# A change to a kernel

A Trainium2 kernel in raw Bass. Each change is traced through the code before it is run; then its result is given, and at the end why.

## The inputs

From the reference program:

~~~python
D_MODEL = 1024
BATCH = 1
SEQ = 1024
DEPTH = 1
DEC_BATCH = 8
DEC_SEQ = 1
PAST_LEN = 8192
PAGE_SIZE = 128
MIX_WIDTH = D_MODEL
SSM_WIDTH = MIX_WIDTH // 2
CONV_WIDTH = MIX_WIDTH - SSM_WIDTH
SSM_GROUP = 16
N_SSM_GROUPS = SSM_WIDTH // SSM_GROUP
SSM_STATE = 64
CONV_K = 3
CONV_HEADS = 8
D_FF = 2816
IN_PROJ_WIDTH = SSM_WIDTH + 3 * CONV_WIDTH
EPS = 1e-6
DT_MIN = 1e-3
DT_MAX = 1e-1
kernel_name = "hymba_s5_shortconv_macaron_step"
~~~

The reference program's inputs, by name, type and shape:

~~~text
x_prompt: float32 [1, 1024, 1024]
x_sample: float32 [8, 1, 1024]
state_ssm_re: float32 [1, 8, 32, 64]
state_ssm_im: float32 [1, 8, 32, 64]
state_conv: float32 [1, 8, 2, 512]
ffn1_norm: float32 [1, 1024]
ffn1_w_gate: float32 [1, 1024, 2816]
ffn1_w_up: float32 [1, 1024, 2816]
ffn1_w_down: float32 [1, 2816, 1024]
mix_norm: float32 [1, 1024]
w_in: float32 [1, 1024, 2048]
ssm_lambda_re: float32 [1, 32, 64]
ssm_lambda_im: float32 [1, 32, 64]
ssm_log_dt: float32 [1, 32]
ssm_b_re: float32 [1, 32, 64, 16]
ssm_b_im: float32 [1, 32, 64, 16]
ssm_c_re: float32 [1, 32, 16, 64]
ssm_c_im: float32 [1, 32, 16, 64]
ssm_d: float32 [1, 512]
ssm_w_glu: float32 [1, 512, 512]
ssm_b_glu: float32 [1, 512]
conv_w: float32 [1, 3, 512]
w_out: float32 [1, 1024, 1024]
ffn2_norm: float32 [1, 1024]
ffn2_w_gate: float32 [1, 1024, 2816]
ffn2_w_up: float32 [1, 1024, 2816]
ffn2_w_down: float32 [1, 2816, 1024]
final_norm: float32 [1024]
~~~

## The kernel

This version passes the check below. Parts that the changes do not touch are left out, as marked.

~~~python
from contextlib import ExitStack
import numpy as np
import concourse.bass as bass
from concourse import mybir
F32 = mybir.dt.float32
F32R = mybir.dt.float32r
ALU = mybir.AluOpType
ACT = mybir.ActivationFunctionType
P = 128
D = 1024
DC = D // P
SEQ = 1024
DEC = 8
S8 = 8
NK = SEQ // S8
NT = SEQ + DEC
TB = 3
TW = NT // TB
QW = TW // 4
NPAIR = TB * DC // 2
XN = TB * DC
# ... lines 22 to 28 left out
NS = 64
# ... lines 30 to 40 left out
        self.slot, self.before = slot, before
# ... lines 42 to 45 left out
def plan():
    units, used, weights, loaded = {}, [0, 0], {}, [0, 0, 0]
    def weigh(name, slot, times=1):
        weights[name] = (slot, loaded[slot])
        loaded[slot] += times
    def add(name, slot, weighted=False, times=1, weights_in=None):
        units[name] = Unit(slot, used[slot])
# ... lines 53 to 59 left out
    for j, slot in enumerate((2, 1, 0, 1)):
# ... lines 61 to 92 left out
TILES = TB * DC
# ... lines 94 to 100 left out
PASSES = 2 * PAIRS2
A11, A12, A21, A22, S1, S2, S3, S4 = range(8)
B13, B23, B11, B21, B22, T1, T2, T3, T4 = range(9)
PRODUCTS = {"V1a": (A11, B13, "v", True, False), "V1b": (A12, B23, "v", False, True),
# ... lines 105 to 109 left out
SUMS = ["U2", "C11", "U3", "C22", "U4", "C12", "C21"]
ORDER = ["V1a", "V1b", "M1", "M2", "M6", "M5", "M7", "V2a", "M3", "M4", "V2b"]
PLAIN = [(0, 0, "v"), (1, 0, "y"), (0, 1, "x"), (1, 1, "v"), (0, 2, "y"), (1, 2, "x")]
PLAIN_X = [(B13, B23), (B11, B21), (T2, B22)]
PLAIN_ORDER = [(n + i, half) for n in (0, 2, 4) for half in range(2) for i in range(2)]
BLOCKS = [(0, 0), (0, 1), (1, 2), (0, 2), (1, 1), (1, 0)]
PLAIN_BLOCKS = [block[:2] for block in PLAIN]
HI_ORDER = [A11, A12, S1, S2, S3, A21, S4, A22]
PLAIN_HI = [A11, A12, A21, A22]
# ... lines 119 to 152 stand in the diff
        return stack.enter_context(nc.sbuf_tensor(name, shape, dt))
    def sem(name):
        return ctx.enter_context(nc.semaphore(name))
    def dram(name, shape):
        return nc.dram_tensor(name, shape, F32, kind="Internal").ap()
    with ctx:
        HT = sb("HT", [P, DC, NT])
        st = ExitStack()
        XHX = sb("XHX", [P, 3, 4, TW], F32R, st)
        st2 = ExitStack()
# ... lines 163 to 172 left out
        S = sb("S", [P, NT])
# ... lines 174 to 185 left out
        AP8 = sb("AP8", [P, S8, 3, GP])
        DT = sb("DT", [32, GP])
        DM = sb("DM", [32, C16])
        st = ExitStack()
        XD = sb("XD", [DEC, D], F32, st)
        JUNK = sb("JUNK", [P, D], F32, st)
        st.close()
        WT = sb("WT", [P, GP, 2, P], F32, st)
        st.close()
        T2RAW = sb("T2RAW", [P, 4, TW], F32, st)
        sb("over_HH", [P, 2 * NT - 4 * TW], F32, st)
        st2 = ExitStack()
        B12 = sb("B12", [P, 4, TW], F32, st2)
        st2.close()
        HR = sb("HR", [P, 2, NT], F32, st)
        st.close()
        HH = sb("HH", [P, 2, NT], F32R)
        HL = sb("HL", [P, 2, NT], F32R)
        st = ExitStack()
        PROD = sb("PROD", [P, 2, GP, C16], F32, st)
        st.close()
# ... lines 207 to 210 left out
        st2 = ExitStack()
# ... lines 212 to 217 left out
        st = ExitStack()
# ... lines 219 to 226 left out
        AST = [sb(f"AST{n}", [P, 512], F32, st) for n in range(2)]
        st.close()
        SQ = sb("SQ", [P, NT])
        st = ExitStack()
# ... lines 231 to 244 left out
        st2 = ExitStack()
# ... lines 246 to 251 left out
        st = ExitStack()
# ... lines 253 to 256 left out
        st2 = ExitStack()
# ... lines 258 to 274 left out
        st.close()
        OUT = sb("OUT", [P, 4, D], F32, st)
        st.close()
        UH, UL, UR = [None] * 8, [None] * 8, [None] * 8
        def low(name):
            nest = ExitStack()
            lo = sb(name + "_lo", [P, 512], F32R, nest)
            nest.close()
            return lo, sb(name + "_raw", [P, 512], F32, st)
        def unit_slot(k):
            UH[k] = sb(f"U{k}_hi", [P, 512], F32R, st)
            UL[k], UR[k] = low(f"U{k}")
        for k in (S3, S4, A21, A22):
            unit_slot(k)
        DQH0 = sb("DQH0", [P, 512], F32R, st)
        DQL0, DQR0 = low("DQ0")
        DQL2, DQR2 = low("DQ2")
        unit_slot(A11)
        st2 = ExitStack()
        GF = sb("GF", [P, D], F32, st2)
        st2.close()
        for k in (A12, S1, S2):
            unit_slot(k)
        st.close()
        DQ = [(DQH0, DQL0, DQR0), (DQH1, DQL1, DQR1), (DQH2, DQL2, DQR2), (UH[S2], UL[S2], UR[S2])]
# ... lines 300 to 303 left out
        def xh(u):
            return XHM[:, u] if u < 6 else XHX[:, u - 6]
        def xl(u):
            return XLM[:, u] if u < 6 else XLX[:, u - 6]
        def xr(u):
            return XRM[:, u] if u < 6 else XRX[:, u - 6]
        def x_raw(i):
            tb, c = divmod(i, DC)
            return ((xr(B13), xr(B23)), (xr(T1), xr(T4)), (B12, xr(T3)))[tb][c // 4][:, c % 4]
        PAIRS = [ctx.enter_context(nc.psum_tensor(f"bank_pair{n}", [P, 1024], F32)) for n in range(3)]
        AB = [[PAIRS[0][:, 0:512], PAIRS[0][:, 512:1024], PAIRS[2][:, 0:512]],
# ... lines 315 to 330 left out
        x_in = [sem(f"x_in_{s}") for s in range(S8 + 1)]
# ... lines 332 to 341 left out
        xn_tmp = sem("xn_tmp")
# ... lines 343 to 349 left out
        spread_free = sem("spread_free")
# ... lines 351 to 391 left out
        unit_ready = [sem(f"unit_ready_{k}") for k in range(8)]
        xu_hi = sem("xu_hi")
        t_made = sem("t_made")
        xu_ready = [sem(f"xu_ready_{u}") for u in range(9)]
        products = sem("products")
        copied = sem("copied")
        summed = sem("summed")
        silu_done = sem("silu_done")
        h_raw = sem("h_raw")
        h_high = sem("h_high")
        h_split = sem("h_split")
# ... lines 403 to 405 left out
        pair_full = sem("pair_full")
        pair_free = sem("pair_free")
        out_full = sem("out_full")
        block = ctx.enter_context(nc.Block())
        def cols(tb):
            return slice(tb * TW, (tb + 1) * TW)
        def norm_square(k, i):
            if i % 6 < 3:
                return SQ[:, (i % 6) * TW:(i % 6 + 1) * TW]
            return LATE[4 + i % 3][:, :] if k == 1 else S[:, cols(i % 3)]
        BANK = [{"x": AB[g][0], "y": AB[g][1], "v": AB[g][2]} for g in range(2)]
        def gated(block):
# ... lines 418 to 423 stand in the diff
            return (S, T)[i % 6 // 3][:, (i % 3) * TW:(i % 3 + 1) * TW]
        OB = [(AB[0][0], AB[0][1]), (AB[1][0], AB[1][1]), (AB[0][2], AB[1][2])]
        alone = {
# ... lines 427 to 453 left out
        def wait_xn(eng, k):
            eng.wait_ge(*low_count(k, XN - 2))
            eng.wait_ge(*low_count(k, XN - 1))
        def take(eng, unit, bank=0):
            if isinstance(unit.before, int) and 3 * unit.before + bank == 0:
                return
            eng.wait_ge(banks_free[unit.slot], 3 * unit.before + bank)
# ... lines 461 to 477 left out
        def _(sp):
# ... lines 479 to 494 left out
            sp.dma_start(XD[:, :], xs_rows).then_inc(x_in[S8], 16)
# ... lines 496 to 532 left out
            with nc.allow_non_contiguous_dma(reason="32 bytes a row, small"):
                sp.dma_start(U[0:C16, :, 0:DEC], ug[:, :, SEQ:NT]).then_inc(u_in, 16)
                sp.dma_start(U[P - C16:P, :, DEC + NK:UC], ug[:, :, SEQ:NT]).then_inc(u_in, 16)
# ... lines 536 to 550 left out
            for j in range(WC):
                q = slice(4 * j, 4 * j + 4)
                sp.dma_start(T0[:, q], T0D[:, q]).then_inc(y_tab[j], 16)
                for g2 in range(2):
                    half = slice(g2 * NS, (g2 + 1) * NS)
                    sp.dma_start(CB[half, q, :, g2, :].rearrange("p g r n -> p (g r) n"),
                                 CAD[half, 8 * j:8 * j + 8, C16:]).then_inc(y_tab[j], 16)
# ... lines 558 to 560 left out
            for j in range(WC):
# ... lines 562 to 572 left out
                with nc.allow_non_contiguous_dma(reason="32 bytes a row, small"):
                    sp.dma_start(zg[:, :, SEQ:NT], Z[0:C16, j % 2, :, 0:DEC]).then_inc(z_out[j], 16)
# ... lines 575 to 588 left out
            def load_unit(t, k):
                p, g = divmod(t, 2)
                f, first = 2 * p + k // 2, 4 * (k % 2)
# ... lines 592 to 610 stand in the diff
                sp.dma_start(quarter(n)[2][:, :].rearrange("p (f m) -> p f m", f=2), src.rearrange("(f p) m -> p f m", p=P)
                             ).then_inc(dq_in[quarter_slot(n)], 16)
            load_unit(0, A21)
            load_unit(0, A22)
            load_unit(1, A11)
            load_unit(1, A12)
            sp.wait_ge(small_out, 16 * 7)
            sp.wait_ge(gate_done, TB * WC)
            load_unit(0, A11)
# ... lines 620 to 623 left out
            for t in range(PASSES):
# ... lines 625 to 631 left out
                if g == 0:
                    if p == 0:
                        sp.wait_ge(xn_tmp, 3 * XN)
                    load_quarter(4 * p)
                if t + 2 < PASSES:
                    load_unit(t + 2, A21)
                if g == 0:
                    load_quarter(4 * p + 1)
                    load_quarter(4 * p + 2)
# ... lines 641 to 647 stand in the diff
                sp.wait_ge(out_done, n + 1)
                if s < S8:
                    sp.dma_start(y_rows[:, s, :], OUT[:, n % 4, :]).then_inc(y_out[n % 4], 16)
# ... lines 651 to 654 left out
        @block.tensor
        def _(pe):
            def product3(out, wh, wl, xh, xl, first, last):
                pe.matmul(out, wh, xh, start=first, stop=False)
                pe.matmul(out, wh, xl, start=False, stop=False)
                return pe.matmul(out, wl, xh, start=False, stop=last)
# ... lines 661 to 684 left out
            def project(unit, weight, xh=XH, xl=XL, k=DC, x_wait=None, down=None):
# ... lines 686 to 689 left out
                for tb in range(TB):
                    if x_wait is not None:
# ... lines 692 to 704 left out
            def project_two(units, weights, k, after):
                for tb in range(TB):
                    for unit in units:
                        bank_wait(unit, tb)
                    for group in (((0, 1),) if k > 0 and tb < TB - 1 else ((0,), (1,))):
# ... lines 710 to 713 left out
                        for c in range(DC):
# ... lines 715 to 717 left out
                            for n in group:
# ... lines 719 to 721 left out
                                if c == DC - 1:
                                    last.then_inc(banks_full[units[n].slot], 1)
# ... lines 724 to 735 left out
            def norm_spread(k, tb):
                n = TB * (k - 1) + tb
                pe.wait_ge(rcp_done, n + 1)
                for q in range(4):
                    last = pe.matmul(AB[1][tb][:, q * QW:(q + 1) * QW], RQ[:, n, q:q + 1].broadcast_to([QW, P]),
                                     IDENT[0:QW, 0:QW], start=True, stop=True)
                last.then_inc(spread_full, 1)
# ... lines 743 to 794 left out
            def x_spread(s):
                m = P if s < S8 else DEC
                bank, earlier = x_bank(s)
                if earlier is not None:
                    pe.wait_ge(spread_free, earlier + 1)
# ... lines 800 to 807 left out
            def parameters():
                pe.wait_ge(par_set, 3)
                pe.wait_ge(xt_free, 2 * (S8 + 1))
# ... lines 811 to 858 left out
            for c in range(WC):
# ... lines 860 to 862 left out
                if c == 0:
                    keep_clock(DB[0], 60)
                    pe.wait_ge(u_in, 16 * 10)
                    for n, items in enumerate(V_BANKS):
                        unit, b = UNITS[("v", n // 3)], n % 3
                        bank_wait(unit, b)
                        for q, i in enumerate(items):
                            ri, g = divmod(i, GP)
                            for g2 in range(2):
                                half = slice(g2 * NS, (g2 + 1) * NS)
# ... lines 873 to 878 left out
            pe.wait_ge(down_free, TILES * d + DC)
# ... lines 880 to 913 left out
            for j in range(WC):
                if j >= 2:
                    pe.wait_ge(down_free, TILES * (DOWNS + j - 2) + 20)
# ... lines 917 to 922 left out
            pe.wait_ge(down_free, TILES * (DOWNS + WC))
# ... lines 924 to 927 left out
            keep_clock(AB[0][0], 8)
            def pair_tile(p, n):
# ... lines 930 to 936 stand in the diff
                hi, lo, _ = quarter(4 * p + q)
                out = DB[at % 2][:, 0:TW]
                for x in range(2):
# ... lines 940 to 973 stand in the diff
                    pe.wait_ge(summed, sum_count(t, "U2"))
                if name == "V2a":
                    pe.wait_ge(summed, sum_count(t, "C11"))
                if name == "M3":
# ... lines 978 to 990 stand in the diff
                        last = product3(BANK[g][bank][:, 0:TW], UH[k][:, m], UL[k][:, m], xh(u)[:, c], xl(u)[:, c],
                                        first and c == 0, final and c == 3)
                        if c == 3:
                            last.then_inc(products, 1)
                        if g == 0:
                            for n in range(TILES):
                                if TILE_AFTER[n] == 4 * i + c:
                                    pair_tile(p - 1, n)
            p = PAIRS2 - 1
            def out_tile(n):
                s = OUT_ORDER[n]
# ... lines 1002 to 1008 stand in the diff
                m = NK if s < S8 else DEC
                for c in range(DC):
# ... lines 1011 to 1013 left out
            for n in range(TILES):
# ... lines 1015 to 1022 left out
        def _(act):
            def split_hi(slot, n, k=DC, unit=None, down=None):
# ... lines 1025 to 1029 left out
                act.activation(WH[:, slot, 0:k * P], RAW[:, slot, 0:k * P], ACT.Copy).then_inc(w_hi[slot], 1)
            def h_hi(d, par, tb, wait):
                act.wait_ge(*wait)
                if not (isinstance(d, int) and d < 2):
                    act.wait_ge(down_full, TILES * (d - 1))
                act.activation(HH[:, par, cols(tb)], T[:, cols(tb)], ACT.Copy).then_inc(hi_done, 1)
            def upper(k, i):
                tb, c = divmod(i, DC)
                act.wait_ge(xn_tmp, XN * k + i + 1)
                act.activation(XH[:, c, cols(tb)], ring(i), ACT.Copy).then_inc(xn_hi, 1)
            def spread(n, columns, src):
                act.wait_ge(spread_full, n + 1)
                act.activation(R[:, columns], src, ACT.Copy).then_inc(spread_free, 1)
            def x_upper(i, u):
                act.wait_ge(xn_tmp, 2 * XN + i + 1)
                act.activation(xh(u)[:, i % 4], x_raw(i), ACT.Copy).then_inc(xu_hi, 1)
            def unit_hi(t, k):
                slot = slot_of(t, k)
                if k in (A11, A12):
                    if t == 0:
                        act.wait_ge(plain_in[k], 16)
                    else:
                        act.wait_ge(a_in[k], 16 * t)
                    src = UR[slot]
                elif k in (A21, A22):
                    act.wait_ge(a_in[k], 16 * (t + 1))
                    src = AST[k - 2]
                    if t == 0:
                        act.wait_ge(gate_done, TB * WC)
# ... lines 1059 to 1066 stand in the diff
                    for c in range(first, last):
                        i = DC * tb + c
                        act.wait_ge(down_free, TILES * d + DC * tb + c + 1)
                        if i >= 6:
                            act.wait_ge(acc_done, NPAIR * (k - 1) + (i - 6) // 2 + 1)
                        act.activation(norm_square(k, i), HT[:, c, cols(tb)], ACT.Square).then_inc(sq_done, 1)
# ... lines 1073 to 1085 left out
                if k == 2:
                    act.wait_ge(unit_ready[A21], 1)
                    act.wait_ge(unit_ready[A22], 1)
# ... lines 1089 to 1111 left out
            def ffn(which, down):
                ug, uu = UNITS["gate" + which], UNITS["up" + which]
                wg, wu = GATE[which], UP[which]
                def silu(f, blocks=range(TB)):
                    for tb in blocks:
# ... lines 1117 to 1122 left out
                        act.activation(S[:, cols(tb)], AB[0][tb][:, 0:TW], ACT.Silu).then_inc(banks_free[0], 1)
# ... lines 1124 to 1200 left out
            def evict(unit, tb, dst):
                act.wait_ge(banks_full[unit.slot], unit.full(tb))
                take(act, unit, tb)
                act.activation(dst[:, cols(tb)], AB[unit.slot][tb][:, 0:TW], ACT.Copy).then_inc(banks_free[unit.slot], 1)
# ... lines 1205 to 1225 left out
            for n in range(12):
# ... lines 1227 to 1229 left out
                if n < 8:
                    act.activation(WT[:, 2 * n:2 * n + 2, :, :].rearrange("p g r n -> p (g r n)"), AB[unit.slot][b][:, :],
                                   ACT.Copy).then_inc(banks_free[unit.slot], 1)
# ... lines 1233 to 1297 left out
            act.activation(VO[:, :], AB[unit.slot][0][0:16, :], ACT.Copy).then_inc(banks_free[unit.slot], 3)
# ... lines 1299 to 1301 left out
            for tb in range(TB):
                for j in range(WC):
# ... lines 1304 to 1306 left out
                    act.activation(ZH[:, j, cols(tb)], ZT[:, j, cols(tb)], ACT.Copy).then_inc(z_hi, 1)
            split_hi(2, DOWNS, down=DOWNS - 1)
            for j in range(WC):
                unit = UNITS[("glu", j)]
                for tb in range(TB):
# ... lines 1312 to 1315 left out
                    act.activation(S[:, cols(tb)], AB[unit.slot][tb][:, 0:TW], ACT.Sigmoid, bias=BG[:, j:j + 1]
# ... lines 1317 to 1321 left out
                if j == 3:
                    split_hi(*WEIGHTS["last_s"], unit=UNITS[("glu", 3)])
                if 1 <= j < WC - 1:
# ... lines 1325 to 1330 stand in the diff
                act.activation(quarter(n)[0][:, :], quarter(n)[2][:, :], ACT.Copy).then_inc(dq_hi, 1)
            def silu(t, name, bank, block):
                act.wait_ge(products, products_after(t, name))
                act.activation(gated(block), BANK[0][bank][:, 0:TW], ACT.Silu).then_inc(silu_done, 1)
            def silu_sum(t, name, block):
                act.wait_ge(summed, sum_count(t, name))
                act.activation(gated(block), gated(block), ACT.Silu).then_inc(silu_done, 1)
            def copy_m1(t):
# ... lines 1339 to 1357 stand in the diff
                x_upper(i, B22)
            silu_plain(2)
# ... lines 1360 to 1384 stand in the diff
                    unit_hi(t + 1, A11)
                    quarter_hi(4 * p - 1)
                    unit_hi(t + 1, A12)
                    unit_hi(t + 1, S1)
                    unit_hi(t + 1, S2)
                    silu_sum(t, "C22", (1, 2))
                    unit_hi(t + 1, S3)
                    unit_hi(t + 1, A21)
                    quarter_hi(4 * p)
                    silu_sum(t, "C12", (0, 2))
                    silu_sum(t, "C21", (1, 1))
                    unit_hi(t + 1, S4)
                    silu(t, "V2b", "y", (1, 0))
# ... lines 1398 to 1405 stand in the diff
                    if more:
                        unit_hi(t + 1, A11)
                    quarter_hi(4 * p + 2)
                    if more:
                        unit_hi(t + 1, A12)
                    if more:
                        unit_hi(t + 1, S1)
                        unit_hi(t + 1, S2)
                    h_hi2(p, 2)
# ... lines 1415 to 1436 left out
        def _(dve):
            def f(t):
                return t.bitcast(F32)
# ... lines 1440 to 1454 left out
            def add_tile(d, tb, j, scale):
                dve.wait_ge(down_full, TILES * d + DC * tb + j + 1)
# ... lines 1457 to 1468 left out
            def scaled(k, i):
                tb, c = divmod(i, DC)
                if k < 2 and i >= 6:
                    dve.wait_ge(*low_count(k, i - 6))
                dve.scalar_tensor_tensor(ring(i) if k < 2 else x_raw(i), HT[:, c, cols(tb)], GAIN[:, k, c:c + 1], R[:, cols(tb)], ALU.mult,
                                         ALU.mult).then_inc(xn_tmp, 1)
            def lower(k, i):
                tb, c = divmod(i, DC)
                dve.wait_ge(xn_hi, XN * k + i + 1)
# ... lines 1478 to 1487 left out
            def norm(k, d, scale, splits=()):
                def reciprocal(tb):
                    n = TB * (k - 1) + tb
                    dve.wait_ge(rt_done, n + 1)
                    dve.reciprocal(RQ[:, n, :], RQ[:, n, :]).then_inc(rcp_done, 1)
                for tb in range(TB):
                    for j in range(DC):
# ... lines 1495 to 1499 left out
                        if tb == 2 and j == 3:
                            dve.wait_ge(h_ready, 3 * d + 3)
                            dve.wait_ge(gains_in, 32)
                            dve.wait_ge(spread_free, S8 + 1 + TB * (k - 1) + 1)
# ... lines 1504 to 1508 left out
                reciprocal(1)
                if k == 1:
                    normalised(k, 0, {6: lambda: reciprocal(2)}, ahead=3)
                    for tb in range(1, TB):
                        dve.wait_ge(spread_free, S8 + 1 + TB * (k - 1) + tb + 1)
                        normalised(k, tb)
                    return
# ... lines 1516 to 1546 stand in the diff
                dve.tensor_tensor(xl(u), T2RAW[:, :, :] if u == T2 else xr(u), f(xh(u)), ALU.subtract
                                  ).then_inc(xu_ready[u], 1)
            def ffn(which, down):
                ug, uu = UNITS["gate" + which], UNITS["up" + which]
# ... lines 1551 to 1579 left out
                if down == 0:
                    dve.wait_ge(disc_p, 2)
                    dve.reciprocal(TMP[:, 12, :], TMP[:, 7, :]).then_inc(den_inv, 1)
# ... lines 1583 to 1594 left out
            def parameters():
# ... lines 1596 to 1601 left out
                for ri in range(2):
                    dve.wait_ge(par_full, 2 + ri)
                    for g2 in range(2):
                        half = slice(g2 * NS, (g2 + 1) * NS)
                        src = DB[1 - ri][half, :].rearrange("p (g e c) -> p g e c", e=2, c=C16)[:, :, g2, :]
                        dve.tensor_scalar(CA[half, :, ri, 0:C16], src, (1.0, -1.0)[ri], None, ALU.mult).then_inc(c_done, 1)
# ... lines 1608 to 1610 left out
            def x_tile(s):
# ... lines 1612 to 1617 left out
                dve.reciprocal(RS[0:m, s:s + 1], RS[0:m, s:s + 1]).then_inc(rcp_x, 1)
# ... lines 1619 to 1621 left out
            def x_scaled(tb, last_tile):
                if tb == 0:
                    dve.wait_ge(gain_in, 16)
                dve.wait_ge(spread_free, last_tile + 1)
# ... lines 1626 to 1657 left out
            steps = [0]
            def step_done(ins):
                steps[0] += 1
                ins.then_inc(conv_step, 1)
                dve.wait_ge(conv_step, steps[0])
# ... lines 1663 to 1751 left out
            def unit_lo(t, k):
                if k == A11:
                    dve.wait_ge(s_made, made_count(t, S3))
                if k == A12 or k == S2:
# ... lines 1756 to 1763 stand in the diff
                dve.tensor_tensor(lo[:, :], raw[:, :], f(hi[:, :]), ALU.subtract).then_inc(dq_ready, 1)
            def pair_add(p, n):
                tb, j = tile_of(p, n)
                at = TILES * p + n
                dve.wait_ge(pair_full, at + 1)
                dve.scalar_tensor_tensor(HT[:, j, cols(tb)], DB[at % 2][:, 0:TW], 0.5, HT[:, j, cols(tb)], ALU.mult, ALU.add
                                         ).then_inc(pair_free, 1)
# ... lines 1771 to 1777 stand in the diff
                dve.tensor_tensor(at(dst), BANK[t % 2][bank][:, 0:TW], at(block), ALU.add).then_inc(summed, 1)
            def u2_c11(t):
                combine(t, "U2", "M6", "x", (0, 1), (0, 2))
# ... lines 1781 to 1789 left out
            def mul(t, name, bank, block):
                p = t // 2
                dve.wait_ge(products, products_after(t, name))
                dve.wait_ge(silu_done, silu_count(p, block))
                dve.tensor_tensor(hidden(block), BANK[1][bank][:, 0:TW], gated(block), ALU.mult).then_inc(h_raw, 1)
            def mul_sum(t, name, block):
                p = t // 2
                dve.wait_ge(summed, sum_count(t, name))
# ... lines 1798 to 1821 stand in the diff
                        for n in range(TILES):
                            if 4 * i <= TILE_AFTER[n] < 4 * i + 4:
                                pair_add(p - 1, n)
                        if name == "M6":
                            u2_c11(t)
                        if name == "M5":
                            quarter_lo(4 * p - 1)
# ... lines 1829 to 1879 left out
            def out_tile(n):
# ... lines 1881 to 1883 left out
                dve.reciprocal(RS[0:m, s:s + 1], RS[0:m, s:s + 1]).then_inc(rcp_x, 1)
# ... lines 1885 to 1901 left out
        def _(pool):
# ... lines 1903 to 1920 left out
            def lower(k, first, last):
                for i in range(first, last):
# ... lines 1923 to 1925 left out
                    pool.wait_ge(xn_hi, XN * k + i + 1)
# ... lines 1927 to 1929 left out
            def norm(k):
                for m in range(NPAIR):
                    pool.wait_ge(sq_done, XN * (k - 1) + 2 * m + 2)
# ... lines 1933 to 1939 left out
            pool.tensor_tensor(WL[:, 1, :], RAW[:, 1, :], WH[:, 1, :].bitcast(F32), ALU.subtract).then_inc(w_split[1], 1)
# ... lines 1941 to 1949 left out
            pool.wait_ge(xt_full, 2 * (S8 + 1))
            pool.wait_ge(sq_x, S8 + 1)
# ... lines 1952 to 2112 left out
            for j in range(WC):
                for g2 in range(2):
                    pool.memset(CB[g2 * NS:(g2 + 1) * NS, 4 * j:4 * j + 4, :, 1 - g2, :], 0.0).then_inc(cb_zero, 1)
# ... lines 2116 to 2123 stand in the diff
                    ins = pool.tensor_tensor(UR[S1][:, :], AST[0][:, :], AST[1][:, :], ALU.add)
                elif k == S2:
                    pool.wait_ge(a_in[A11], 16 * t)
                    pool.wait_ge(s_made, made_count(t, S1))
                    ins = pool.tensor_tensor(UR[S2][:, :], UR[S1][:, :], UR[A11][:, :], ALU.subtract)
                elif k == S3:
                    ins = pool.tensor_tensor(UR[S3][:, :], UR[A11][:, :], AST[0][:, :], ALU.subtract)
                else:
                    pool.wait_ge(a_in[A12], 16 * t)
                    pool.wait_ge(s_made, made_count(t, S2))
                    ins = pool.tensor_tensor(UR[S4][:, :], UR[A12][:, :], UR[S2][:, :], ALU.subtract)
                ins.then_inc(s_made, 1)
            def unit_lo(t, k):
                pool.wait_ge(u_hi, hi_count(t, k))
                slot = slot_of(t, k)
                raw = AST[k - 2] if k in (A21, A22) else UR[slot]
                pool.tensor_tensor(UL[slot][:, :], raw[:, :], UH[slot][:, :].bitcast(F32), ALU.subtract
                                   ).then_inc(unit_ready[slot], 1)
# ... lines 2142 to 2166 stand in the diff
                unit_lo(t, A22)
                unit_lo(t, S4)
_OUTS = [("y_prompt", (1, SEQ, D)), ("y_sample", (DEC, 1, D)), ("re_prompt", (1, 1, G, NS)), ("im_prompt", (1, 1, G, NS)),
# ... lines 2170 to 2184 left out
~~~

## The check

Each version is built for the chip and then run in the instruction-level simulator with its race detector on. The run must end, and the outputs must be finite and agree with the reference within bounds. A version can fail by a data race, a semaphore race, a deadlock, NaN or inf, wrong values, a read of memory that it has not written, or a refusal by the build. The simulator fills memory that was never written with NaN and refuses most reads of bytes that still belong to an earlier tile.

## Change 1, to the kernel above

~~~diff
--- before.py
+++ after.py
@@ -119,34 +119,39 @@
 MADE_ORDER = [S1, S2, S3, S4]
 OUT_ORDER = [6, 7, 8, 3, 4, 5, 0, 1, 2]
 def products_after(t, name):
-    return len(PLAIN_ORDER) + len(ORDER) * (t - 1) + ORDER.index(name) + 1
-def plain_after(n):
-    return PLAIN_ORDER.index((n, 1)) + 1
-def slot_used(t, slot):
-    if t == 0:
-        steps = [i + 1 for i, (n, half) in enumerate(PLAIN_ORDER) if slot_of(0, 2 * PLAIN[n][0] + half) == slot]
-        return max(steps) if steps else None
-    return max(products_after(t, name) for name in ORDER if PRODUCTS[name][0] == slot)
+    return 2 * len(PLAIN_ORDER) + len(ORDER) * (t - 2) + ORDER.index(name) + 1
+def plain_after(t, n):
+    return len(PLAIN_ORDER) * t + PLAIN_ORDER.index((n, 1)) + 1
+def slot_of(t, unit):
+    return ({A11: S3, A12: S4}, {A21: S1, A22: S2})[t].get(unit, unit) if t < 2 else unit
+def ready_count(t):
+    return max(t, 1)
+def slot_free(t, slot):
+    if t > 2:
+        return max(products_after(t - 1, name) for name in ORDER if PRODUCTS[name][0] == slot)
+    steps = [len(PLAIN_ORDER) * g + i + 1 for g in range(t) for i, (n, half) in enumerate(PLAIN_ORDER)
+             if slot_of(g, 2 * PLAIN[n][0] + half) == slot]
+    return max(steps) if steps else None
 def sum_count(t, name):
-    return len(SUMS) * (t - 1) + SUMS.index(name) + 1
+    return len(SUMS) * (t - 2) + SUMS.index(name) + 1
 def silu_count(p, block):
-    return len(BLOCKS) * p + (PLAIN_BLOCKS if p == 0 else BLOCKS).index(block) + 1
-def slot_of(t, unit):
-    return {A11: S3, A12: S4}.get(unit, unit) if t == 0 else unit
-def ready_count(t, unit):
-    return t + 1 if unit in (A21, A22, S3, S4) else t
+    return len(BLOCKS) * p + blocks_of(p).index(block) + 1
+def blocks_of(p):
+    return PLAIN_BLOCKS if p == 0 else BLOCKS
+def split_after(p, tb):
+    return len(BLOCKS) * p + max(n + 1 for n, block in enumerate(blocks_of(p)) if block[1] == tb)
 def hi_count(t, unit):
-    if t == 0:
-        return PLAIN_HI.index(unit) + 1
-    return len(PLAIN_HI) + len(HI_ORDER) * (t - 1) + HI_ORDER.index(unit) + 1
+    if t < 2:
+        return len(PLAIN_HI) * t + PLAIN_HI.index(unit) + 1
+    return 2 * len(PLAIN_HI) + len(HI_ORDER) * (t - 2) + HI_ORDER.index(unit) + 1
 def made_count(t, unit):
-    return len(MADE_ORDER) * (t - 1) + MADE_ORDER.index(unit) + 1
+    return len(MADE_ORDER) * (t - 2) + MADE_ORDER.index(unit) + 1
 def tile_of(p, n):
     if p == PAIRS2 - 1:
         return TB - 1 - n // DC, n % DC
     q, r = divmod(n, 6)
-    return TB - 1 - r // 2, 2 * q + r % 2
-TILE_AFTER = [1 + 43 * n // TILES for n in range(TILES)]
+    return r // 2 if p == 0 else TB - 1 - r // 2, 2 * q + r % 2
+TILE_AFTER = [5 + 38 * n // TILES for n in range(TILES)]
 def hybrid_trunk(nc, a, o):
     ctx = ExitStack()
     def sb(name, shape, dt=F32, stack=ctx):
@@ -418,6 +423,8 @@
             return (S, T)[block[0]][:, cols(block[1])]
         def hidden(block):
             return HR[:, block[0], cols(block[1])]
+        def h_block(p, n):
+            return gated(PLAIN_BLOCKS[n]) if p == 0 else hidden(BLOCKS[n])
         def pair_of(k, m):
             return LATE[m % 4][:, :] if k == 1 else T[:, cols(m % 3)]
         def ring(i):
@@ -592,19 +599,19 @@
                 if k < 2:
                     dst = UR[slot_of(t, k)]
                     if t > 1:
-                        sp.wait_ge(products, slot_used(t - 1, k))
+                        sp.wait_ge(products, slot_free(t, k))
                 else:
                     dst = AST[k - 2]
                     if t > 0:
-                        sp.wait_ge(unit_ready[k], t)
-                    if t > 1:
+                        sp.wait_ge(unit_ready[slot_of(t - 1, k)], ready_count(t - 1))
+                    if t > 2:
                         sp.wait_ge(s_made, made_count(t - 1, S3 if k == A21 else S1))
                 sp.dma_start(dst[:, :].rearrange("p (c m) -> p c m", m=P), wide[g][:, first:first + 4, f * P:(f + 1) * P]
                              ).then_inc(plain_in[k] if t == 0 and k < 2 else a_in[k], 16)
             def load_quarter(n):
                 p, q = divmod(n, 4)
                 if n == 4 * PAIRS2 - 1:
-                    sp.wait_ge(products, slot_used(PASSES - 1, S2))
+                    sp.wait_ge(products, slot_free(PASSES, S2))
                 elif n >= 3:
                     sp.wait_ge(pair_full, 6 * (n - 2))
                 src = a["ffn2_w_down"][0][2 * p * P:(2 * p + 2) * P, 256 * q:256 * (q + 1)]
@@ -641,7 +648,7 @@
                 if t + 2 < PASSES:
                     load_unit(t + 2, A22)
             load_quarter(4 * PAIRS2 - 1)
-            sp.wait_ge(products, slot_used(PASSES - 1, A12))
+            sp.wait_ge(products, slot_free(PASSES, A12))
             sp.dma_start(GF[:, :], a["final_norm"].rearrange("(o d) -> o d", o=1).to_broadcast([P, D])).then_inc(gf_in, 16)
             y_rows = o["y_prompt"].rearrange("b (k s) d -> (b k) s d", s=S8)
             for n, s in enumerate(OUT_ORDER):
@@ -930,7 +937,7 @@
                 tb, j = tile_of(p, n)
                 q = j // 2
                 pe.wait_ge(dq_ready, 4 * p + q + 1)
-                pe.wait_ge(h_split, len(BLOCKS) * p + 6 - tb)
+                pe.wait_ge(h_split, split_after(p, tb))
                 at = TILES * p + n
                 if at >= 2:
                     pe.wait_ge(pair_free, at - 1)
@@ -940,34 +947,36 @@
                     m = slice(256 * x + (j % 2) * P, 256 * x + (j % 2 + 1) * P)
                     last = product3(out, hi[:, m], lo[:, m], HH[:, x, cols(tb)], HL[:, x, cols(tb)], x == 0, x == 1)
                 last.then_inc(pair_full, 1)
-            for i, (n, half) in enumerate(PLAIN_ORDER):
-                f, tb, bank = PLAIN[n]
-                k, u = slot_of(0, 2 * f + half), PLAIN_X[tb][half]
-                pe.wait_ge(unit_ready[k], 1)
-                if half == 0 and n >= 3:
-                    pe.wait_ge(silu_done, n - 2)
-                for c in range(4):
-                    pe.wait_ge(xu_ready[u], c + 1)
-                    m = slice(c * P, (c + 1) * P)
-                    last = product3(BANK[0][bank][:, 0:TW], UH[k][:, m], UL[k][:, m], xh(u)[:, c], xl(u)[:, c],
-                                    half == 0 and c == 0, half == 1 and c == 3)
-                last.then_inc(products, 1)
-                if i == 1:
-                    norm_spread(2, 2)
+            for t in range(2):
+                for i, (n, half) in enumerate(PLAIN_ORDER):
+                    f, tb, bank = PLAIN[n]
+                    k, u = slot_of(t, 2 * f + half), PLAIN_X[tb][half]
+                    pe.wait_ge(unit_ready[k], ready_count(t))
+                    if half == 0 and n >= 3:
+                        pe.wait_ge((silu_done, h_raw)[t], n - 2)
+                    for c in range(4):
+                        if t == 0:
+                            pe.wait_ge(xu_ready[u], c + 1)
+                        m = slice(c * P, (c + 1) * P)
+                        last = product3(BANK[t][bank][:, 0:TW], UH[k][:, m], UL[k][:, m], xh(u)[:, c], xl(u)[:, c],
+                                        half == 0 and c == 0, half == 1 and c == 3)
+                    last.then_inc(products, 1)
+                    if t == 0 and i == 1:
+                        norm_spread(2, 2)
             def product_wait(t, name):
                 p, g = divmod(t, 2)
-                if name == "V1a" and t == 2:
-                    pe.wait_ge(silu_done, len(PLAIN))
-                if name == "V1a" and t >= 3:
+                if name == "V1a" and p == 1:
+                    pe.wait_ge((silu_done, h_raw)[g], len(PLAIN))
+                if name == "V1a" and p >= 2:
                     pe.wait_ge(summed, sum_count(t - 2, "C12"))
-                if name == "M1" and t >= 3:
+                if name == "M1" and p >= 2:
                     pe.wait_ge(summed, sum_count(t - 2, "C21"))
                 if name == "M2" and g == 0 and p >= 2:
                     pe.wait_ge(silu_done, silu_count(p - 1, (1, 0)))
                 if name == "M2" and g == 1 and p >= 1:
                     pe.wait_ge(h_raw, 6 * p)
                 if name == "M6":
-                    pe.wait_ge(copied, t)
+                    pe.wait_ge(copied, t - 1)
                 if name == "M5":
                     pe.wait_ge((silu_done, h_raw)[g], silu_count(p, (0, 0)) if g == 0 else 6 * p + 1)
                 if name == "M7":
@@ -978,13 +987,13 @@
                     pe.wait_ge(summed, sum_count(t, "U4"))
                 if name == "M4":
                     pe.wait_ge(summed, sum_count(t, "U3"))
-            for t in range(1, PASSES):
+            for t in range(2, PASSES):
                 p, g = divmod(t, 2)
                 for i, name in enumerate(ORDER):
                     k, u, bank, first, final = PRODUCTS[name]
-                    pe.wait_ge(unit_ready[k], ready_count(t, k))
+                    pe.wait_ge(unit_ready[k], ready_count(t))
                     product_wait(t, name)
-                    if t == 1 and u >= T1:
+                    if t == 2 and u >= T1:
                         pe.wait_ge(xu_ready[u], 5 if u == T2 else 1)
                     for c in range(4):
                         m = slice(c * P, (c + 1) * P)
@@ -1002,7 +1011,7 @@
                 if n == 0:
                     pe.wait_ge(silu_done, 6 * PAIRS2)
                     pe.wait_ge(h_raw, 6 * PAIRS2)
-                    pe.wait_ge(summed, len(SUMS) * (PASSES - 1))
+                    pe.wait_ge(summed, len(SUMS) * (PASSES - 2))
                 if n >= 3:
                     pe.wait_ge(out_done, n - 2)
                 pe.wait_ge(pair_free, TILES * p + DC * (n // 3 + 1))
@@ -1059,8 +1068,8 @@
                 else:
                     act.wait_ge(s_made, made_count(t, k))
                     src = UR[k]
-                if t > 0 and slot_used(t - 1, k) is not None:
-                    act.wait_ge(products, slot_used(t - 1, k))
+                if slot_free(t, slot) is not None:
+                    act.wait_ge(products, slot_free(t, slot))
                 act.activation(UH[slot][:, :], src[:, :], ACT.Copy).then_inc(u_hi, 1)
             def norm(k, d, free_unit):
                 def squares(tb, first, last):
@@ -1325,6 +1334,8 @@
                     split_hi(2, DOWNS + j, down=DOWNS + j - 1)
             for k in PLAIN_HI:
                 unit_hi(0, k)
+            unit_hi(1, A11)
+            unit_hi(1, A12)
             norm(2, DOWNS + 3, [UNITS[("glu", 3)]])
             def quarter_hi(n):
                 act.wait_ge(dq_in[quarter_slot(n)], 16 if n == 4 * PAIRS2 - 1 else 16 * (n // 3 + 1))
@@ -1339,19 +1350,23 @@
                 act.wait_ge(products, products_after(t, "M1"))
                 act.activation((gated, hidden)[t % 2]((0, 1)), BANK[t % 2]["x"][:, 0:TW], ACT.Copy).then_inc(copied, 1)
             def h_hi2(p, n):
-                x, tb = BLOCKS[n]
+                x, tb = blocks_of(p)[n]
                 act.wait_ge(h_raw, 6 * p + n + 1)
-                act.activation(HH[:, x, cols(tb)], hidden(BLOCKS[n]), ACT.Copy).then_inc(h_high, 1)
+                act.activation(HH[:, x, cols(tb)], h_block(p, n), ACT.Copy).then_inc(h_high, 1)
             def silu_plain(n):
                 f, tb, bank = PLAIN[n]
-                act.wait_ge(products, plain_after(n))
+                act.wait_ge(products, plain_after(0, n))
                 act.activation(gated((f, tb)), BANK[0][bank][:, 0:TW], ACT.Silu).then_inc(silu_done, 1)
             def x_unit_hi(u, made):
                 act.wait_ge(t_made, made)
+                if u == T2:
+                    act.wait_ge(products, len(PLAIN_ORDER) + PLAIN_ORDER.index((5, 0)) + 1)
                 act.activation(xh(u), T2RAW[:, :, :] if u == T2 else xr(u), ACT.Copy).then_inc(xu_hi, 1)
             act.wait_ge(sums_done, 2 * NPAIR)
             silu_plain(0)
             silu_plain(1)
+            unit_hi(1, A21)
+            unit_hi(1, A22)
             for i in range(2 * DC, 2 * DC + 4):
                 x_upper(i, T2)
             for i in range(2 * DC + 4, XN):
@@ -1360,25 +1375,34 @@
             silu_plain(3)
             x_unit_hi(T1, 2)
             x_unit_hi(T4, 3)
-            unit_hi(1, A11)
-            unit_hi(1, A12)
-            unit_hi(1, S1)
+            silu_plain(4)
             x_unit_hi(T3, 4)
-            silu_plain(4)
-            unit_hi(1, S2)
-            unit_hi(1, S3)
             silu_plain(5)
+            quarter_hi(0)
+            h_hi2(0, 0)
+            h_hi2(0, 1)
+            quarter_hi(1)
+            quarter_hi(2)
+            h_hi2(0, 2)
+            h_hi2(0, 3)
+            unit_hi(2, A11)
             x_unit_hi(T2, 4)
-            unit_hi(1, A21)
-            quarter_hi(0)
-            unit_hi(1, S4)
-            unit_hi(1, A22)
-            quarter_hi(1)
-            for t in range(1, PASSES):
+            unit_hi(2, A12)
+            unit_hi(2, S1)
+            unit_hi(2, S2)
+            h_hi2(0, 4)
+            h_hi2(0, 5)
+            unit_hi(2, S3)
+            unit_hi(2, A21)
+            unit_hi(2, S4)
+            unit_hi(2, A22)
+            for t in range(2, PASSES):
                 p, g = divmod(t, 2)
                 more = t + 1 < PASSES
                 if g == 0:
                     act.wait_ge(h_raw, 6 * p)
+                    if p == 1:
+                        act.wait_ge(h_split, 6)
                     silu(t, "V1b", "v", (0, 0))
                     copy_m1(t)
                     silu_sum(t, "C11", (0, 1))
@@ -1398,8 +1422,7 @@
                     unit_hi(t + 1, A22)
                     quarter_hi(4 * p + 1)
                 else:
-                    if p >= 1:
-                        act.wait_ge(pair_full, TILES * p)
+                    act.wait_ge(pair_full, TILES * p)
                     h_hi2(p, 0)
                     copy_m1(t)
                     h_hi2(p, 1)
@@ -1516,31 +1539,26 @@
                 def x_lower(i, u):
                     dve.wait_ge(xu_hi, i + 1)
                     dve.tensor_tensor(xl(u)[:, i % 4], x_raw(i), f(xh(u)[:, i % 4]), ALU.subtract).then_inc(xu_ready[u], 1)
-                for i in range(3, DC):
-                    scaled(k, i)
-                    if i < 7:
-                        x_lower(i - 3, B13)
-                    if i == 5:
-                        reciprocal(2)
-                dve.wait_ge(spread_free, S8 + 1 + TB * (k - 1) + 2)
-                for i in range(DC, 2 * DC):
-                    scaled(k, i)
-                    if DC + 1 <= i < DC + 5:
-                        x_lower(i - 1, B11)
-                dve.wait_ge(spread_free, S8 + 1 + TB * (k - 1) + 3)
-                for i in range(2 * DC, XN):
-                    scaled(k, i)
-                    if 2 * DC + 1 <= i < 2 * DC + 5:
-                        x_lower(i - 1, T2)
-                dve.wait_ge(xn_tmp, 3 * XN)
-                dve.wait_ge(xu_ready[B11], 4)
+                units = [B13, B23, B11, B21, T2, B22]
+                for tb in range(TB):
+                    dve.wait_ge(spread_free, S8 + 1 + TB * (k - 1) + tb + 1)
+                    for c in range(3 if tb == 0 else 0, DC):
+                        i = DC * tb + c
+                        scaled(k, i)
+                        if i > 3:
+                            x_lower(i - 1, units[(i - 1) // 4])
+                        else:
+                            for n in range(3):
+                                x_lower(n, B13)
+                        if i == 5:
+                            reciprocal(2)
+                x_lower(XN - 1, B22)
+                dve.wait_ge(xu_ready[B22], 4)
                 dve.tensor_tensor(xr(T1), B12[:, :, :], xr(T1), ALU.subtract).then_inc(t_made, 1)
                 dve.wait_ge(t_made, 1)
                 dve.tensor_tensor(T2RAW[:, :, :], xr(T3), xr(T1), ALU.subtract).then_inc(t_made, 1)
                 dve.wait_ge(t_made, 2)
-                dve.wait_ge(xu_ready[B21], 4)
                 dve.tensor_tensor(xr(T4), xr(T4), T2RAW[:, :, :], ALU.subtract).then_inc(t_made, 1)
-                dve.wait_ge(xu_ready[B22], 4)
                 dve.tensor_tensor(xr(T3), xr(T3), B12[:, :, :], ALU.subtract).then_inc(t_made, 1)
             def x_unit_lo(u, number):
                 dve.wait_ge(xu_hi, XN + number)
@@ -1756,8 +1774,10 @@
                     dve.wait_ge(s_made, made_count(t, S4))
                 if k == S1:
                     dve.wait_ge(s_made, made_count(t, S2))
+                slot = slot_of(t, k)
+                raw = AST[k - 2] if k in (A21, A22) else UR[slot]
                 dve.wait_ge(u_hi, hi_count(t, k))
-                dve.tensor_tensor(UL[k][:, :], UR[k][:, :], f(UH[k][:, :]), ALU.subtract).then_inc(unit_ready[k], 1)
+                dve.tensor_tensor(UL[slot][:, :], raw[:, :], f(UH[slot][:, :]), ALU.subtract).then_inc(unit_ready[slot], 1)
             def quarter_lo(n):
                 dve.wait_ge(dq_hi, n + 1)
                 hi, lo, raw = quarter(n)
@@ -1771,7 +1791,7 @@
             def combine(t, name, product, bank, block, dst, after=None):
                 dve.wait_ge(products, products_after(t, product))
                 if after is None:
-                    dve.wait_ge(copied, t)
+                    dve.wait_ge(copied, t - 1)
                 else:
                     dve.wait_ge(summed, sum_count(t, after))
                 at = (gated, hidden)[t % 2]
@@ -1798,24 +1818,45 @@
                 dve.wait_ge(silu_done, silu_count(p, block))
                 dve.tensor_tensor(hidden(block), hidden(block), gated(block), ALU.mult).then_inc(h_raw, 1)
             def h_lo2(p, n):
-                x, tb = BLOCKS[n]
+                x, tb = blocks_of(p)[n]
                 dve.wait_ge(h_high, 6 * p + n + 1)
-                dve.tensor_tensor(HL[:, x, cols(tb)], hidden(BLOCKS[n]), f(HH[:, x, cols(tb)]), ALU.subtract
+                dve.tensor_tensor(HL[:, x, cols(tb)], h_block(p, n), f(HH[:, x, cols(tb)]), ALU.subtract
                                   ).then_inc(h_split, 1)
+            def mul_plain(n):
+                f, tb, bank = PLAIN[n]
+                dve.wait_ge(products, plain_after(1, n))
+                dve.wait_ge(silu_done, n + 1)
+                dve.tensor_tensor(gated((f, tb)), BANK[1][bank][:, 0:TW], gated((f, tb)), ALU.mult).then_inc(h_raw, 1)
+            unit_lo(1, A21)
+            unit_lo(1, A22)
+            x_unit_lo(T1, 1)
+            mul_plain(0)
+            mul_plain(1)
             x_unit_lo(T4, 2)
-            unit_lo(1, S1)
+            quarter_lo(0)
+            h_lo2(0, 0)
+            h_lo2(0, 1)
             x_unit_lo(T3, 3)
-            unit_lo(1, S2)
-            unit_lo(1, A11)
-            unit_lo(1, S3)
+            mul_plain(2)
+            mul_plain(3)
+            quarter_lo(1)
+            h_lo2(0, 2)
+            h_lo2(0, 3)
+            mul_plain(4)
+            mul_plain(5)
+            unit_lo(2, S1)
+            unit_lo(2, A11)
+            h_lo2(0, 4)
+            h_lo2(0, 5)
+            unit_lo(2, A12)
             x_unit_lo(T2, 4)
-            unit_lo(1, A12)
-            quarter_lo(0)
-            quarter_lo(1)
-            for t in range(1, PASSES):
+            unit_lo(2, S2)
+            unit_lo(2, S3)
+            quarter_lo(2)
+            for t in range(2, PASSES):
                 p, g = divmod(t, 2)
                 more = t + 1 < PASSES
-                if g == 1 and p >= 1:
+                if g == 1:
                     dve.wait_ge(pair_full, TILES * p)
                 for i, name in enumerate(ORDER):
                     if g == 0:
@@ -2116,8 +2157,7 @@
             pool.wait_ge(cb_zero, 2 * WC)
             pool.wait_ge(conv_step, 10 * WC)
             def make(t, k):
-                if slot_used(t - 1, k) is not None:
-                    pool.wait_ge(products, slot_used(t - 1, k))
+                pool.wait_ge(products, slot_free(t, k))
                 if k == S1:
                     pool.wait_ge(a_in[A21], 16 * (t + 1))
                     pool.wait_ge(a_in[A22], 16 * (t + 1))
@@ -2142,25 +2182,12 @@
             pool.wait_ge(gate_done, TB * WC)
             for k in PLAIN_HI:
                 unit_lo(0, k)
+            unit_lo(1, A11)
+            unit_lo(1, A12)
             norm(2)
-            def x_lower(i, u):
-                pool.wait_ge(xu_hi, i + 1)
-                pool.tensor_tensor(xl(u)[:, i % 4], x_raw(i), xh(u)[:, i % 4].bitcast(F32), ALU.subtract
-                                   ).then_inc(xu_ready[u], 1)
-            for i in range(4, DC):
-                x_lower(i, B23)
-            for i in range(DC + 4, 2 * DC):
-                x_lower(i, B21)
-            make(1, S1)
-            make(1, S2)
-            for i in range(2 * DC + 4, XN):
-                x_lower(i, B22)
-            pool.wait_ge(xu_hi, XN + 1)
-            pool.tensor_tensor(xl(T1), xr(T1), xh(T1).bitcast(F32), ALU.subtract).then_inc(xu_ready[T1], 1)
-            for t in range(1, PASSES):
-                if t > 1:
-                    make(t, S1)
-                    make(t, S2)
+            for t in range(2, PASSES):
+                make(t, S1)
+                make(t, S2)
                 make(t, S3)
                 unit_lo(t, A21)
                 make(t, S4)
~~~

### Trace

1. Hunks in order.
- Helpers: `products_after`, `plain_after(t, n)`, `hi_count`, `made_count`, `sum_count` now count two plain passes; `slot_of(1, ·)` maps A21→S1, A22→S2; `ready_count(t)=max(t,1)`; `slot_free` replaces `slot_used`; `split_after`, `tile_of` for p=0, `TILE_AFTER` from 5.
- `h_block`: for p=0 the hidden block lives in S/T.
- SP `load_unit`, `load_quarter`, GF: new waits.
- PE: `h_split` wait, plain loop for t=0,1 on BANK[t], Strassen loop from t=2.
- ACT: `unit_hi` wait, early `unit_hi(1, ·)`, T2 wait, new prologue.
- DVE: all `x_lower` moved here, waits on `xu_ready[B11]`, `[B21]` dropped, `mul_plain`, new prologue.
- Pool: `unit_lo(1, A11/A12)` early, `x_lower` and the T1 low part removed.

2. `products`. Plain passes give 12+12=24. PLAIN_ORDER is (0,0),(1,0),(0,1),(1,1),(2,0),(3,0),(2,1),(3,1),(4,0),(5,0),(4,1),(5,1). `plain_after(0,n)` = 3,4,7,8,11,12; pass 1 gives 15,16,19,20,23,24. Slots of pass 0: S3,S4,A21,A22; pass 1: A11,A12,S1,S2. `slot_free(2,·)`: S3 9, S4 11, A21 10, A22 12, A11 21, A12 23, S1 22, S2 24. `slot_free(1, slot)` is None for all four pass-1 slots, which pass 0 does not touch.

3. `unit_ready`. After the plain passes each of the eight slots stands at 1; pass 2 lifts each to 2 = `ready_count(2)`. SP: `load_unit(1, A21)` waits `unit_ready[A21]>=1`; `load_unit(2, A21)` waits `unit_ready[S1]>=1`, posted by DVE `unit_lo(1, A21)`, the last reader of AST[0] for pass 1; t=3 waits `unit_ready[A21]>=2` and `s_made>=3`. The counts hold.

4. `u_hi`. ACT order: four of pass 0 (1-4), A11, A12 (5,6), A21, A22 (7,8), then pass 2 in A11, A12, S1, S2, S3, A21, S4, A22, which is HI_ORDER (9-16). `hi_count(1,A21)=7`. Matches.

5. Deadlock through SP? In the loop at t=0 SP waits `xn_tmp>=3*XN` only after lines 625-631; the place of `load_unit(1, A21/A22)` is in lines left out. If they stand in 620-623, their own waits are only for Pool's pass-0 lows. ACT now runs `unit_hi(1, A21)` before `x_upper(16..)`, and DVE needs those `x_upper` before `scaled` reaches 72: `x_lower(16)` follows `scaled(17)`. A load behind `xn_tmp>=72` would hang; since the loop at t loads t+2, the pass-1 loads precede it.

6. ACT `silu_plain(0)`, `(1)` need products 3,4: B13 and B23 lows. DVE issues `x_lower(0..2)` after `scaled(3)`, `x_lower(3..6)` with i=4..7, and `x_lower(7)` only after `scaled(8)`, behind `spread_free` for tb=1. Product 3 needs `xu_ready[B23]>=4`, so it needs that spread, which PE issues inside its norm before the plain loop (`norm_spread(2,2)` alone sits at i==1, after two B13 products and `reciprocal(2)` at i=5). tb=2 needs ACT `spread` for block 2; its position in ACT's norm is left out, but it precedes `silu_plain(0)` or the old tb=2 `scaled` would depend alike. `x_upper(8..15)` lie in ACT's norm, left out. `x_lower(7)` depends on spread 1 only; no cycle is seen.

7. Dropped waits on DVE. `xr(T1) = B12 - xr(T1)` overwrites what `x_lower(8..11)` read; `xr(T4)` what `x_lower(12..15)` read. `dve.wait_ge(xu_ready[B22], 4)` waits on the last `x_lower`, on the same strict-FIFO queue, and it comes after all of them. `scaled(23)` is covered through `xu_hi>=24`. ACT's reads of the raw values are covered by `xu_hi`. Closed, provided the detector carries order along one engine.

8. T1 low part. Pool's version is removed; DVE `x_unit_lo(T1, 1)` waits `xu_hi>=25`, the `x_unit_hi(T1,2)`. `xu_ready[T1]` reaches 1 for PE at t=2. T2: `x_unit_hi(T2)` overwrites xh(T2), last read by (5,0) of pass 1, count 12+9+1=22, the wait written. `xu_hi` order T1,T4,T3,T2 = 25..28. `xl(T2)` is ordered by `xu_hi>=28`.

9. T2RAW, B12 and HR overlay each other. HR is now first written at t=3 (`copy_m1`, `mul`), after products of pass 3, which follow M-products needing `xu_ready[T2]>=5`. That is why p=0 uses S/T. HH is separate. Closed.

10. PSUM of pass 1. BANK[1] v,y,x for n=0..2 are first written without a new wait; before, pass 1 began on BANK[1] after pass 0 too, and PE's earlier waits cover them. `norm_spread` writes AB[1][tb]: AB[1][2] is BANK[1]["v"], read by ACT `spread`; PE pass 0 waits on `xu_ready[T2]`, downstream of `spread_free` for tb=2. AB[1][0], [1] likewise through B13, B11. For n>=3, PE waits `h_raw>=n-2`: n=3 bank v after mul 0 (v), n=4 y after 1, n=5 x after 2. At t=2 V1a waits `silu_done>=6`, t=3 `h_raw>=6`. Closed.

11. S/T for p=0. `mul_plain(n)` waits `silu_done>=n+1`; `h_hi2` waits `h_raw`; `h_lo2` waits `h_high`. Pass 2 overwrites S/T after `act.wait_ge(h_split, 6)`, which covers DVE and ACT reads; DVE's combines follow `copied`. HH and HL writes at p=0 against the last PE down projection: PE products come later in PE order and gate them.

12. `split_after(0,tb)` = 2,4,6; for BLOCKS: tb0 max of positions 1,6 → 6, tb1 5, tb2 4, equal to old `6-tb`. `tile_of(0,n)` runs tb 0,0,1,1,2,2.

13. Quarters and cycles at t=2. ACT `quarter_hi(0..2)` moves early, needing DQ loads after `xn_tmp>=72` and `load_unit(2,A21)`, which needs DVE `unit_lo(1,A21)`. Fine. ACT `unit_hi(2,A11)` needs products 21, which needs `h_raw>=2` and load (2,A11). DVE `unit_lo(2,S1)` waits `s_made>=2` (Pool, products 24, loads) and `u_hi>=11`; ACT reaches it without `h_hi2(0,4)`. `unit_lo(2,A11)` waits `s_made>=3`: Pool `make(2,S3)` needs no DVE. `unit_lo(2,A12)` needs S4 made, after Pool `unit_lo(2,A21)`, `u_hi>=14`, after `h_hi2(0,4/5)` needing `h_raw` 6, already posted. `load_unit(2,A22)` sits after quarters 1,2. `dq_ready` order: 0,1,2, then `quarter_lo(3)` at t=2 M5. In the old code quarter 2 at p=0 came from t=1; now the prologue supplies it. First pair tile at step 5 needs `dq_ready>=1`, `h_split>=2`. Tiles of quarter 3 (n>=18, step 33) follow M5.

14. `make(2,S1)` reads AST after `a_in>=48`, writes UR[S1] after products 22; UR overlays UL. Pass-1 UL[S1] from DVE and UH[S1] from ACT follow `a_in`, behind SP's `gate_done`-linked chain via `unit_ready[A21]`. UR[A11] was already loaded early in the old order; `unit_hi(1,A11)` now runs after pass-0 highs, which wait `gate_done`.

15. Weighing. All counts agree and no cycle was found in the printed lines. The riskiest new access is the overwrite of xh(T2) under pass-1 products, closed by the wait on products 22, and the S/T reuse, closed by `h_split>=6`. The slots S1, S2 written earlier over older overlays remain a possible race in unseen lines. The version is expected to pass.

Verdict before the run: it passes the check (chance of passing: 66 in 100).

### Result

The version failed with a data race.

~~~text
RaceCondition: Single-core race (core 0)
READ(T2RAW) without proper synchronization with prior op WRITE(HH) which is Activation instruction #526, but this READ is only synchronized with Activation instructions through #523.
Prior Instruction I-12148 : ACT Activation wait:S[h_raw]>=3 out=[dt.float32r@HH_set+344:[[2064, 128], [1, 344]]] in=[dt.float32@S_set+344:[[1032, 128], [1, 344]], 0, 1, 0] func=ActivationFunctionType.Copy  update:S[h_high]++1
Current Instruction I-12156 : ACT Activation wait:S[products]>=22 out=[dt.float32r@XHX_set:[[4128, 128], [1, 1376]]] in=[dt.float32@T2RAW_set:[[1376, 128], [1, 1376]], 0, 1, 0] func=ActivationFunctionType.Copy  update:S[xu_hi]++1
~~~

## Trying a fix

The current instruction, I-12156, is `x_unit_hi(T2, 4)` reading `T2RAW`; the prior one, I-12148 with `h_raw>=3`, is `h_hi2(0, 2)` writing `HH` at 344. `T2RAW` (4 * 344 = 1376 elements) and `over_HH` are closed before `HH` is allocated, so `T2RAW` lies under the first 1376 of the 2064 elements of `HH`. The change put `h_hi2(0, 0)` to `h_hi2(0, 3)` ahead of the T2 high part; blocks 0, 1, 2 and 4 overlap it. A wait alone would only read overwritten data. DVE's `x_unit_lo(T2, 4)` reads `T2RAW` later still. Both T2 reads must finish before the first p=0 `HH` write. Since products 22 needs `h_raw>=3`, `mul_plain(2)` must also precede `h_lo2(0, 0)`, or ACT and DVE deadlock.

~~~diff
--- before.py
+++ after.py
@@ -1380,4 +1380,6 @@
             silu_plain(5)
             quarter_hi(0)
+            x_unit_hi(T2, 4)
+            act.wait_ge(xu_ready[T2], 5)
             h_hi2(0, 0)
             h_hi2(0, 1)
@@ -1387,5 +1389,4 @@
             h_hi2(0, 3)
             unit_hi(2, A11)
-            x_unit_hi(T2, 4)
             unit_hi(2, A12)
             unit_hi(2, S1)
@@ -1835,9 +1836,10 @@
             x_unit_lo(T4, 2)
             quarter_lo(0)
-            h_lo2(0, 0)
-            h_lo2(0, 1)
             x_unit_lo(T3, 3)
             mul_plain(2)
             mul_plain(3)
+            x_unit_lo(T2, 4)
+            h_lo2(0, 0)
+            h_lo2(0, 1)
             quarter_lo(1)
             h_lo2(0, 2)
@@ -1850,5 +1852,4 @@
             h_lo2(0, 5)
             unit_lo(2, A12)
-            x_unit_lo(T2, 4)
             unit_lo(2, S2)
             unit_lo(2, S3)
~~~

ACT reads `T2RAW`, waits for `xu_ready[T2]>=5` (four `x_lower`, one `x_unit_lo`), and only then writes `HH`. DVE posts `h_raw` 4 before waiting for the T2 high part, so products 22 can complete and no cycle appears. The orders of `xu_hi`, `h_high`, `h_raw` and `dq_ready` stay the same. The main risk is a second fault hidden by this one, such as an overlay in left-out lines under the earlier quarter or unit writes. Chance of passing: 77 in 100.

The patched version passed the check.

The pass confirms that with both T2 reads ahead of `h_hi2(0, 0)` the race is gone and no deadlock follows; the patched version was not run on a chip. The patch cures the fault and keeps both plain passes. It gives up an overlap: the first p=0 splits could run before products 22 and now wait behind it. No run tested the DVE reorder or the `xu_ready[T2]` wait alone. No other printed place needs mending.

## Why change 1 failed

The rule comes from the allocation code: every read of `T2RAW` must precede the first `HH` write to words 0 to 1375 that comes after `T2RAW` is written. Before the change, `x_unit_hi(T2, 4)` and `x_unit_lo(T2, 4)` stood in the prologues, ahead of DVE's first `h_raw` increment, which every `h_hi2` awaits. A chip would compute wrong values too (not run), since the writes of blocks 0 and 1 are ordered before the read and destroy T2.

The trace in hindsight. Step 9 went wrong: "T2RAW, B12 and HR overlay each other … HH is separate." `B12` and `HR` do overlay each other; the claims about `T2RAW` and `HH` are false. `T2RAW` and `over_HH` stay live while `B12` and `HR` are allocated, so `T2RAW` overlays neither. After `st.close()`, `HH` lands on `T2RAW` plus `over_HH`, and `HL` on `B12`/`HR`. The name `over_HH` and its size `2 * NT - 4 * TW` show this. The step checked the first write of `HR` and never compared the first writes of `HH` with the last read of `T2RAW`. Its "That is why p=0 uses S/T" rests in part on the same false overlay.

Step 8 checked the destination of `x_unit_hi(T2, 4)` but not its source. Step 11 tested the p=0 `HH` writes only against the down projection. Step 15 took over the error of step 9, looked for overlay risk only at slots S1 and S2, and so expected a pass. The semaphore counts of steps 2, 4 and 12 recount correctly.

To carry over. When a change moves a buffer's first write earlier or another's last read later in a kernel that reuses SBUF through `ExitStack.close()`, work out the word offsets of each allocation. Then check, on the words that two tensors share, that every read of a value held through one tensor is ordered before the write through the other that replaces it. Two such tensors may take turns, as `HR` and `HL` do, so the check is made for each use of the words.
